# A change to a kernel

A Trainium2 kernel in raw Bass. Each change is traced through the code before it is run; then its result is given, and at the end why.

## The inputs

From the reference program:

~~~python
D_MODEL = 1024
BATCH = 1
SEQ = 256
DEPTH = 2
N_HEADS = 8
HEAD_DIM = 64
QK_WIDTH = 2 * N_HEADS * HEAD_DIM
V_WIDTH = N_HEADS * 2 * HEAD_DIM
Q_BLOCK = 128
ATTN_SCALE = HEAD_DIM ** -0.5
CONV_WIDTH = 31
D_FF = 3584
N_EXPERTS = 8
TOP_K = 2
PLE_DIM = 256
N_EVEN = (DEPTH + 1) // 2
N_ODD = DEPTH // 2
NORM_EPS = 1e-6
LN_EPS = 1e-5
kernel_name = 'hybrid_diffattn_conformer_moe_ple'
~~~

The reference program's inputs, by name, type and shape:

~~~text
x: float32 [1, 256, 1024]
p: float32 [2, 1, 256, 256]
mix_norm_g: float32 [2, 1024]
ffn_norm_g: float32 [2, 1024]
attn_w_qkv: float32 [1, 1024, 3072]
attn_w_o: float32 [1, 1024, 1024]
attn_g_q: float32 [1, 2, 64]
attn_g_k: float32 [1, 2, 64]
attn_lam_q1: float32 [1, 64]
attn_lam_k1: float32 [1, 64]
attn_lam_q2: float32 [1, 64]
attn_lam_k2: float32 [1, 64]
attn_g_sub: float32 [1, 128]
conv_w_pw1: float32 [1, 1024, 2048]
conv_b_pw1: float32 [1, 2048]
conv_w_dw: float32 [1, 31, 1024]
conv_b_dw: float32 [1, 1024]
conv_ln_g: float32 [1, 1024]
conv_ln_b: float32 [1, 1024]
conv_w_pw2: float32 [1, 1024, 1024]
conv_b_pw2: float32 [1, 1024]
ffn_w_gate: float32 [1, 1024, 3584]
ffn_w_up: float32 [1, 1024, 3584]
ffn_w_down: float32 [1, 3584, 1024]
moe_w_router: float32 [1, 1024, 8]
moe_b_router: float32 [1, 8]
moe_w_gate: float32 [1, 8, 1024, 3584]
moe_w_up: float32 [1, 8, 1024, 3584]
moe_w_down: float32 [1, 8, 3584, 1024]
ple_w_proj: float32 [2, 256, 1024]
ple_norm_g: float32 [2, 1024]
ple_gate_norm_g: float32 [2, 1024]
ple_w_gate: float32 [2, 1024, 1024]
~~~

## The kernel

This version passes the check below. Parts that the changes do not touch are left out, as marked.

~~~python
from contextlib import ExitStack
import concourse.bass as bass
from concourse import mybir
F32 = mybir.dt.float32
F32R = mybir.dt.float32r
I32 = mybir.dt.int32
ACT = mybir.ActivationFunctionType
ALU = mybir.AluOpType
AX = mybir.AxisListType.X
P = 128
CW = 512
UNIT = 2 * CW
N_CONSTS = 12
N_LATE = 6
PE_BLOCKS = [0, 1, 2, 3]
DVE_BLOCKS = [4, 5, 6, 7]
RING = 14
SPLIT = 4
def program(nc, x, p, mix_norm_g, ffn_norm_g, attn_w_qkv, attn_w_o, attn_g_q, attn_g_k,
# ... lines 20 to 24 left out
    _, S, D = x.shape
    T = S // P
    KT = D // P
    FF = ffn_w_gate.shape[2]
    STEPS = FF // CW
    NE = moe_w_router.shape[2]
    H = attn_w_o.shape[1] // P
    HD = P // 2
# ... lines 33 to 39 stand in the diff
    assert (T, KT, STEPS, NE, H, NQKV, NO) == (2, 8, 7, 8, 8, 6, 2) and 3 * STEPS * 2 % RING == 0
    EPS, LN_EPS = 1e-6, 1e-5
    NEG = -1e30
    U_QKV = 0
    U_WO = U_QKV + 4 * NQKV
    U_FFN = U_WO + 4 * NO
    JOB = 3 * STEPS * 4
    U_PROJ0 = U_FFN + JOB - 4
    U_GATE0 = U_FFN + JOB + 2
    U_PW1 = U_GATE0 + 4 * NO
    U_PW2 = U_PW1 + 16
    U_MOE = U_PW2 + 4 * NO
# ... lines 52 to 57 left out
    with ExitStack() as ctx:
        def sb(name, shape, dt=F32, to=ctx):
            return to.enter_context(nc.sbuf_tensor(name, shape, dt))
        def sem(name):
            return ctx.enter_context(nc.semaphore(name))
# ... lines 63 to 65 left out
        xres = sb("residual", [P, T, D])
        ident = sb("identity", [P, P])
        iota = sb("iota", [P, P])
# ... lines 69 to 77 left out
        jpos = sb("job_positions", [P, T, NCOL])
        jgate = sb("job_gates", [P, T, NCOL])
        jtab = sb("job_table", [1, 16], I32)
        def overlay(*specs):
            with ExitStack() as phase:
                return [sb(name, shape, dt, phase) for name, shape, dt in specs]
        hhi, = overlay(("h_rows_hi", [P, T, D], F32R))
        xn = sb("normed", [P, T, D])
        ahi, alo = overlay(("act_hi", [P, KT, S], F32R), ("act_lo", [P, KT, S], F32R))
        prob, amix, amixT, ident_r, mask_r = overlay(("prob", [P, 3, 2, 3 * P], F32), ("mixed_prob", [P, 2, 3 * P], F32),
                                    ("mixed_prob_T", [P, 2, 3 * P], F32),
                                    ("identity_r", [P, P], F32R), ("mask_r", [P, P], F32R))
        xehi, xelo, hlo = overlay(("job_act_hi", [P, KT, P], F32R), ("job_act_lo", [P, KT, P], F32R),
                                  ("h_rows_lo", [P, T, D], F32R))
        sb("act_region", [P, 2 * KT * S])
        v_sb, qT, kT, lamv = overlay(("values", [P, T, D], F32), ("q_T", [P, H, S], F32),
                                     ("k_T", [P, H, S], F32), ("lambda_vectors", [P, 4, HD], F32))
        sg, hid, hThi, hTlo, ysb, sel, selg, selT = overlay(
            ("silu_gate", [P, T, CW], F32), ("hidden", [P, T, CW], F32),
# ... lines 97 to 102 stand in the diff
        emb, _, sgm, gbc, pThi, pTlo = overlay(
            ("embedding", [P, T, D], F32), ("beside_hidden_T", [P, D], F32), ("gate_sigmoid", [P, T, CW], F32),
            ("norm_row", [P, D], F32), ("p_T_hi", [P, 2, S], F32R), ("p_T_lo", [P, 2, S], F32R))
        _, pnat = overlay(("before_p_rows", [P, 5 * D], F32), ("p_rows", [P, T, 2 * P], F32))
        sb("stage_region", [P, KT * (TAPS - 1 + S) + 2 * KT * S])
        NDIAG = 8
        def diag(n):
            at = CW + n % 4 * P
            return xn[:, n % NDIAG // 4, at:at + P]
        ps = ctx.enter_context(nc.psum_tensor("psum", [P, 8, CW], F32))
# ... lines 113 to 127 left out
        piece_in = [sem(f"piece_in{i}") for i in range(RING)]
        hi_done = sem("hi_done")
        lo_done = sem("lo_done")
        unit_used = sem("unit_used")
# ... lines 132 to 174 left out
        silu_done = sem("silu_done")
        h_done = sem("h_done")
        hT_ready = sem("hT_ready")
        hThi_done = sem("hThi_done")
        hTlo_done = sem("hTlo_done")
# ... lines 180 to 204 left out
        log_ready = sem("logits_ready")
        r_step = sem("router_exp")
        rm_done = sem("route_mask_done")
        cnt_ready = sem("counts_ready")
        tab_done = sem("job_table_done")
        hf_done = sem("h_rows_done")
        hhi_done = sem("h_rows_hi_done")
# ... lines 212 to 217 stand in the diff
        selT_done = sem("one_hot_T_done")
        y_done = sem("y_done")
        sc_ready = sem("scatter_ready")
        sc_done = sem("scatter_added")
        dve_seq = sem("dve_seq")
        act_seq = sem("act_seq")
        out_ready = sem("out_ready")
        stored = sem("stored")
# ... lines 226 to 233 stand in the diff
            def to(self, n):
                while self.next < n:
                    self.one(self.next, self.j)
                    self.next += 1
        class Order:
            def __init__(self, eng, s):
                self.eng, self.s, self.n = eng, s, 0
            def add(self, ins):
                ins.then_inc(self.s, 1)
                self.n += 1
                return self.n
            def wait(self, n):
                self.eng.wait_ge(self.s, n)
            def step(self, ins):
                self.wait(self.add(ins))
        def raw(u):
            return ring[:, (u // 2) % RING, (u % 2) * UNIT:(u % 2 + 1) * UNIT]
        block = ctx.enter_context(nc.Block())
        @block.sync
        def _(sp):
            def load(piece, src, j, kt=4):
                slot = piece % RING
                if piece >= RING:
                    sp.wait_ge(lo_done, after(2 * (piece - RING) + 2, JOB, j))
                dst = ring[:, slot, :].rearrange("p (t n) -> p t n", t=kt)
                sp.dma_start(dst, src).then_inc(piece_in[slot], 16)
# ... lines 260 to 263 left out
            def feed_forward(first, wg, wu, wd, j=None, proj=None):
                def rows(at, s):
# ... lines 266 to 268 left out
                at = first
# ... lines 270 to 281 left out
            for t in range(T):
                sp.dma_start(xres[:, t, :], x[0, t * P:(t + 1) * P, :]).then_inc(x_in, 16)
            tap_rows = conv_w_dw[0].rearrange("k (c n) -> (k c) n", n=P)
            for i in range(2):
                sp.dma_start(stage_t[i], tap_rows[i * TAPROWS:(i + 1) * TAPROWS, :]).then_inc(consts_in, 16)
            sp.wait_ge(consts_in, 16 * N_CONSTS)
# ... lines 288 to 291 left out
            feed_forward(U_FFN // 2, ffn_w_gate[0], ffn_w_up[0], ffn_w_down[0],
                         proj=ple_w_proj[0])
            for c in range(NO):
                columns((U_GATE0 + 4 * c) // 2, ple_w_gate[0], c)
            for i, c in enumerate((0, 2, 1, 3)):
                columns((U_PW1 + 4 * i) // 2, wpw1, c)
            for c in range(NO):
# ... lines 299 to 305 stand in the diff
                                           for w in (moe_w_gate, moe_w_up, moe_w_down)), j)
            load(U_PROJ1 // 2, ple_w_proj[1].rearrange("(t p) n -> p t n", p=P), jobs, 2)
            for c in range(NO):
                columns((U_GATE1 + 4 * c) // 2, ple_w_gate[1], c, jobs)
            for c in range(NO):
                for t in range(T):
                    sp.wait_ge(out_ready, T * c + t + 1)
                    sp.dma_start(out[0, t * P:(t + 1) * P, c * CW:(c + 1) * CW],
                                 xres[:, t, c * CW:(c + 1) * CW]).then_inc(stored, 16)
            sp.wait_ge(stored, 16 * NO * T)
        @block.gpsimd
        def _(pool):
            pool.memset(ident[:, :], 0.0).then_inc(pool_seq, 1)
# ... lines 319 to 329 left out
            for i, src in enumerate((attn_lam_q1, attn_lam_k1, attn_lam_q2, attn_lam_k2)):
                pool.dma_start(lamv[:, i, :], src.broadcast_to([P, HD])).then_inc(late_in, 16)
            pool.dma_start(wr[:, :, :], moe_w_router[0].rearrange("(t p) e -> p t e", p=P)).then_inc(late_in, 16)
            pool.dma_start(rbias[:, :], moe_b_router.broadcast_to([P, NE])).then_inc(late_in, 16)
            def embedding_inputs(i):
                pool.dma_start(pnat[:, :, :], p[i, 0].rearrange("(t p) d -> p t d", p=P)).then_inc(p_in, 16)
                pool.dma_start(gbc[:, :], ple_norm_g[i:i + 1, :].broadcast_to([P, D])).then_inc(p_in, 16)
# ... lines 337 to 339 left out
            pool.dma_start(cT[:, 0:4, 0:2 * P], conv_b_pw2[0:1, :].rearrange("a (c n) -> a c n", c=4)
                           .broadcast_to([P, 4, 2 * P])).then_inc(b_in, 16)
            pool.wait_ge(alo_done, 24)
            pool.dma_start(ysb[:, :], ffn_norm_g[1:2, :].broadcast_to([P, D])).then_inc(g_in, 16)
# ... lines 344 to 346 left out
        def _(pe):
            def wait_unit(u, j):
                pe.wait_ge(lo_done, after(u + 1, JOB, j))
# ... lines 350 to 353 left out
            def linear_unit(u, i, banks, tiles, j=None, ah=ahi, al=alo):
                wait_unit(u, j)
                s = u % SPLIT
                for k in range(2):
                    kt = 2 * i + k
                    cols = slice(k * CW, (k + 1) * CW)
                    for t in range(tiles):
                        rows = slice(t * P, (t + 1) * P)
                        last = three(ps[:, banks + t, :], ah[:, kt, rows], al[:, kt, rows],
                                     whi[:, s, cols], wlo[:, s, cols], kt == 0, kt == KT - 1)
                last.then_inc(unit_used, 1)
            def transpose_half(src, half, banks=4):
                for b in range(2):
                    bank = banks + 2 * half + b
                    for k in range(2):
                        for t in range(T):
                            kt = 4 * half + 2 * b + k
                            at = k * S + t * P
                            last = pe.transpose(ps[:, bank, at:at + P], src[:, t, kt * P:(kt + 1) * P],
                                                ident[:, :])
                    last.then_inc(tp_ready, 1)
# ... lines 375 to 387 left out
            def hidden_transpose(n, tiles, j):
                pe.wait_ge(h_done, after(n, STEPS, j))
                for t in range(tiles):
                    for k in range(4):
                        last = pe.transpose(ps[:, 2 // (3 - tiles) + t, k * P:(k + 1) * P],
                                            hid[:, t, k * P:(k + 1) * P], ident[:, :])
                last.then_inc(hT_ready, 1)
            def down(u, n, s, tiles, j, side=lambda place: None):
                pe.wait_ge(hTlo_done, after(n, STEPS, j))
                for i in range(4):
                    half = i // 2
                    wait_unit(u + i, j)
                    for k in range(2):
                        kt = 2 * (i % 2) + k
                        cols = slice(k * CW, (k + 1) * CW)
# ... lines 403 to 515 left out
            def p_project(u, j, i):
                pe.wait_ge(pTlo_done, i + 1)
                for k in range(2):
                    wait_unit(u + k, j)
                    s = (u + k) % SPLIT
                    for t in range(T):
                        if j is None and k == 0 and t == 1:
                            pe.wait_ge(hTlo_done, STEPS)
                        for half in range(2):
                            rows, cols = slice(t * P, (t + 1) * P), slice(half * CW, (half + 1) * CW)
                            last = three(ps[:, 2 * t + half, :], pThi[:, k, rows], pTlo[:, k, rows],
# ... lines 527 to 549 left out
            for c in range(4):
                pe.wait_ge(chunk_free, C_PW1 + c - 1)
                for i in range(4):
# ... lines 553 to 556 left out
                    for k in range(2):
                        kt = 2 * i + k
                        for b in range(4):
                            cols = slice(k * CW + b * P, k * CW + (b + 1) * P)
                            bank, at = 2 * (c % 2) + b // 2, (b % 2) * S
                            last = three(ps[:, bank, at:at + S], whi[:, u % SPLIT, cols],
                                         wlo[:, u % SPLIT, cols], ahi[:, kt, :], alo[:, kt, :],
                                         kt == 0 and b % 2 == 0, kt == KT - 1, skip_group_check=True)
                    last.then_inc(unit_used, 1)
                    if c == 0 and i == 1:
                        x_transpose(3, 1)
                if c == 0:
                    pe.wait_ge(rdiag_done, 1)
                    for t in range(T):
                        last = pe.matmul(ps[:, 4, t * P:(t + 1) * P], ones[:, :],
                                         xn[:, 0, S + t * P:S + (t + 1) * P], start=True, stop=True)
                    last.then_inc(rbc_ready, 1)
# ... lines 574 to 582 left out
            for n, ch in enumerate(PE_BLOCKS + DVE_BLOCKS):
# ... lines 584 to 587 left out
                last = pe.matmul(ps[:, 0, 0:S], ones[:, :], cy[:, ch, :], start=n == 0, stop=n == KT - 1)
            last.then_inc(mean_ready, 1)
            for b in range(KT):
                pe.wait_ge(csq_done, b // 4 + 1)
                last = pe.matmul(ps[:, 3, 0:S], ones[:, :], csq[:, b, :], start=b == 0, stop=b == KT - 1)
            last.then_inc(var_ready, 1)
            linear(U_PW2, C_PW2, NO, 5, update=4)
            x_transpose(4, 1)
            for t in range(T):
                rows = slice(t * P, (t + 1) * P)
                for kt in range(KT):
                    pe.wait_ge(alo_done, 24 + kt // 2 + 1)
                    for a in (ahi, alo):
                        last = pe.matmul(ps[:, 0, 2 * t * NE:2 * (t + 1) * NE], a[:, kt, rows], wr2[:, kt, :],
                                         start=kt == 0 and a is ahi, stop=kt == KT - 1 and a is alo)
            last.then_inc(log_ready, 1)
# ... lines 604 to 611 left out
            def gather(bank):
                for k in range(4):
                    kt = 4 * (bank - 2) + k
                    cols = slice(kt * P, (kt + 1) * P)
                    for t in range(T):
                        pe.matmul(ps[:, bank, k * P:(k + 1) * P], hhi[:, t, cols], sel[:, t, :],
                                  start=t == 0, stop=False)
                        last = pe.matmul(ps[:, bank, k * P:(k + 1) * P], hlo[:, t, cols], sel[:, t, :],
                                         start=False, stop=t == T - 1)
                last.then_inc(xe_ready, 1)
            pe.wait_ge(hlo_done, T)
            pe.wait_ge(sel_done, 1)
# ... lines 624 to 636 stand in the diff
                        gather(2)
                    if place == STEPS + 1:
                        gather(3)
                    if place == STEPS + 4:
                        scatter(0)
                def scatter(half):
# ... lines 643 to 649 stand in the diff
                feed_forward(U_MOE, STEPS, 1, j, side, xehi, xelo)
                scatter(1)
            pe.wait_ge(hf_done, 2 * T)
            pe.wait_ge(xelo_done, 2 * small_jobs + 2)
            for half in range(2):
                transpose_half(xn, half, 0)
            pe.wait_ge(alo_done, 4 * 7 + 4)
            with pe.If(small_jobs < jobs):
# ... lines 658 to 664 stand in the diff
            x_transpose(5, 1)
            p_project(U_PROJ1, jobs, 1)
            gate(U_GATE1, 8, jobs, lambda c: None)
        @block.scalar
        def _(act):
            def split_hi(u, j):
                act.wait_ge(piece_in[(u // 2) % RING],
                            after(16 * (u // 2 // RING + 1), 16 * (JOB // 2 // RING), j))
                if u >= SPLIT:
                    act.wait_ge(unit_used, after(u - SPLIT + 1, JOB, j))
                act.activation(whi[:, u % SPLIT, :], raw(u), ACT.Copy).then_inc(hi_done, 1)
            split = Splitter(split_hi)
            own = Order(act, act_seq)
            rows = [(V_MIX, mix_norm_g, 16), (V_FFN, ffn_norm_g, 16), (V_PLEG, ple_gate_norm_g, 16),
# ... lines 679 to 683 left out
            for at, src in ((V_GQ, attn_g_q), (V_GK, attn_g_k)):
                act.dma_start(kT[at:at + 1, 0, 0:P], src.rearrange("l c n -> l (c n)")).then_inc(consts_in, 16)
            act.dma_start(kT[V_GSUB:V_GSUB + 1, 0, 0:P], attn_g_sub).then_inc(consts_in, 16)
            def square_half(r, half):
                act.wait_ge(x_half, 2 * (r - 1) + half + 1)
                cols = slice(half * CW, (half + 1) * CW)
                act.activation(xn[:, 0, cols], xres[:, 0, cols], ACT.Square,
                               accum_out=ssq[:, 2 * half:2 * half + 1]).then_inc(ssq_a, 1)
            def root(r):
                act.wait_ge(sum_done, r)
                act.activation(std, ssum, ACT.Sqrt, bias=eps, scale=1.0 / D).then_inc(std_done, 1)
            def hi_half(tp, half, gain, banks=4):
                for b in range(2):
                    act.wait_ge(tp_ready, tp + 2 * half + b + 1)
                    for k in range(2):
                        kt = 4 * half + 2 * b + k
                        ins = act.activation(ahi[:, kt, :], ps[:, banks + 2 * half + b, k * S:(k + 1) * S],
                                             ACT.Copy, scale=gain(kt))
                    ins.then_inc(ahi_done, 1)
# ... lines 703 to 705 left out
            act.activation(xn[:, 0, :], xres[:, 0, :], ACT.Square, accum_out=ssum[:, 0:1]).then_inc(first_a, 1)
            act.wait_ge(first_a, 1)
            act.wait_ge(first_d, 1)
            act.activation(std, ssum, ACT.Sqrt, bias=eps, scale=1.0 / D).then_inc(first_std, 1)
# ... lines 710 to 712 left out
            def qk_transposed(c):
                act.wait_ge(qkT_ready, c + 1)
                dst, gain = (qT, V_GQ) if c < 2 else (kT, V_GK)
                for t in range(T):
                    ins = act.activation(dst[:, 4 * (c % 2):4 * (c % 2) + 4, t * P:(t + 1) * P],
                                         ps[:, 4 + t, :].rearrange("p (h n) -> p h n", h=4), ACT.Copy,
                                         scale=vecs[:, gain:gain + 1])
                ins.then_inc(qkT_done, 1)
            for c in range(NQKV):
                q = U_QKV + 4 * c + 3
                pair = ps[:, 2 * (c % 2):2 * (c % 2) + 2, :]
                if c < 4:
                    split.to(q + 4)
                    act.wait_ge(unit_used, q + 1)
                    if c:
                        act.wait_ge(qk_ssq, c)
                    act.activation(xn[:, :, CW:D], pair, ACT.Square).then_inc(qk_sq, 1)
# ... lines 730 to 733 left out
                else:
                    split.to(q + 4)
                    act.wait_ge(unit_used, q + 1)
                    act.activation(v_sb[:, :, (c - 4) * CW:(c - 3) * CW], pair, ACT.Copy).then_inc(v_done, 1)
            act.activation(ident_r[:, :], ident[:, :], ACT.Copy)
            act.activation(mask_r[:, :], mask[:, :], ACT.Copy).then_inc(mask_r_done, 1)
            act.wait_ge(late_in, 16 * N_LATE)
            act.activation(wr2[:, :, 0:NE], wr[:, :, :], ACT.Copy).then_inc(wr_done, 1)
            act.wait_ge(lam_part, 1)
            act.activation(lamexp, lamsum, ACT.Exp).then_inc(lam_part, 1)
            def exps(h):
# ... lines 745 to 747 left out
                for t in range(T):
                    for c in range(2):
                        i = 4 * (h % 3) + 2 * t + c
                        keys = slice(0, P) if t == 0 else slice(P, 3 * P)
                        ins = act.activation(prob[:, h % 3, c, keys], ps[:, 2 * (h % 2) + c, keys], ACT.Exp,
# ... lines 753 to 819 left out
            def embed_root(i, u_proj, j):
                act.wait_ge(unit_used, after(u_proj + 2, JOB, j))
                for t in range(T):
                    ins = act.activation(emb[:, t, :], ps[:, 2 * t:2 * t + 2, :].rearrange("p b n -> p (b n)"),
# ... lines 824 to 861 left out
            act.activation(xn[:, 1, S:2 * S], ps[:, 4, 0:S], ACT.Copy).then_inc(rbc_done, 1)
            def sigmoids(cc):
                act.wait_ge(glu_in, cc + 1)
                for b in range(4):
                    ch = 4 * cc + b
                    ins = act.activation(csq[:, b, :], csq[:, b, :], ACT.Sigmoid,
                                         bias=vecs[:, V_BPW1 + KT + ch:V_BPW1 + KT + ch + 1])
                ins.then_inc(glu_sig, 1)
            def diagonals(first, n):
                for m in range(first, n):
# ... lines 872 to 874 left out
                    at = k * KT + PE_BLOCKS[i]
                    act.activation(diag(m), ident[:, :], ACT.Copy, scale=taps[:, at:at + 1]).then_inc(diag_done, 1)
# ... lines 877 to 893 left out
            act.activation(xn[:, 0, 0:S], ps[:, 0, 0:S], ACT.Copy, scale=1.0 / D).then_inc(mean_done, 1)
# ... lines 895 to 898 left out
            act.wait_ge(var_ready, 1)
            act.activation(xn[:, 0, CW:CW + S], ps[:, 3, 0:S], ACT.Sqrt, bias=lneps,
                           scale=1.0 / D).then_inc(cstd_done, 1)
            for b in range(KT):
                act.wait_ge(cn_done, b // 2 + 1)
                act.activation(csq[:, b, :], cy[:, b, :], ACT.Silu, bias=vecs[:, V_LNB + b:V_LNB + b + 1],
                               scale=vecs[:, V_LNG + b:V_LNG + b + 1]).then_inc(cs_done, 1)
# ... lines 906 to 916 stand in the diff
            for t in range(T):
                act.wait_ge(hf_done, t + 1)
                act.activation(hhi[:, t, :], hrow[:, t, :], ACT.Copy).then_inc(hhi_done, 1)
            act.wait_ge(r_step, 1)
            act.activation(small[:, 140:142], small[:, 138:140], ACT.Exp).then_inc(r_step, 1)
            def gather_hi(n, j):
                for b in range(2):
                    act.wait_ge(xe_ready, after(n + b + 1, 2, j))
# ... lines 925 to 935 stand in the diff
                        act.wait_ge(selT_ready, j + 1)
                        act.activation(selT[:, :], ps[:, 3, 0:S], ACT.Copy).then_inc(selT_done, 1)
                split.j, split.next = j, U_MOE + 4
                u = feed_forward(U_MOE, STEPS, 1, j, side)
                gather_hi(2, j)
                for half in range(2):
                    split.to(u + 6 + half)
                    act.wait_ge(unit_used, after(u + 2 * half + 2, JOB, j))
                    act.activation(ysb[:, half * CW:(half + 1) * CW], ps[:, 4 + 2 * half, :],
                                   ACT.Copy).then_inc(y_done, 1)
# ... lines 946 to 955 left out
            act.activation(pThi[:, :, :], ps[:, 0, :].rearrange("p (k n) -> p k n", k=2),
                           ACT.Copy).then_inc(pThi_done, 1)
# ... lines 958 to 969 left out
        def _(dve):
            def split_lo(u, j):
                dve.wait_ge(hi_done, after(u + 1, JOB, j))
                dve.tensor_tensor(wlo[:, u % SPLIT, :], raw(u), whi[:, u % SPLIT, :].bitcast(F32),
                                  ALU.subtract).then_inc(lo_done, 1)
            split = Splitter(split_lo)
            own = Order(dve, dve_seq)
            def square_half(r, half):
                cols = slice(half * CW, (half + 1) * CW)
# ... lines 979 to 988 left out
            def lo_half(m, half, gain, banks=4):
                for b in range(2):
                    dve.wait_ge(ahi_done, 4 * m + 2 * half + b + 1)
                    for k in range(2):
                        kt = 4 * half + 2 * b + k
                        src = ps[:, banks + 2 * half + b, k * S:(k + 1) * S]
                        if gain is None:
                            ins = dve.tensor_tensor(alo[:, kt, :], src, ahi[:, kt, :].bitcast(F32), ALU.subtract)
                        else:
                            ins = dve.scalar_tensor_tensor(alo[:, kt, :], src, gain(kt),
                                                           ahi[:, kt, :].bitcast(F32), ALU.mult, ALU.subtract)
                    ins.then_inc(alo_done, 1)
            def add_half(half, q, banks, r):
                dve.wait_ge(unit_used, q + 1)
                cols = xres[:, :, half * CW:(half + 1) * CW]
                dve.tensor_tensor(cols, cols, ps[:, banks:banks + 2, :], ALU.add).then_inc(x_half, 1)
# ... lines 1005 to 1211 left out
            own.wait(n)
            dve.sem_inc(rdiag_done, 1)
            own.step(dve.memset(cT[:, :, 0:TAPS - 1], 0.0))
            def glu_scale(cc):
                dve.wait_ge(unit_used, U_PW1 + 8 * cc + 8)
# ... lines 1217 to 1222 left out
                dve.sem_inc(chunk_free, 2)
            def glu(cc):
# ... lines 1225 to 1230 left out
                own.wait(n)
                dve.sem_inc(glu_done, 1)
# ... lines 1233 to 1241 left out
            for k in range(TAPS):
                for ch in DVE_BLOCKS:
# ... lines 1244 to 1248 left out
                    own.wait(last_of[ch])
                    ins = dve.scalar_tensor_tensor(cy[:, ch, :], src, w, cy[:, ch, :], ALU.mult, ALU.add)
                    if k < TAPS - 1:
                        last_of[ch] = own.add(ins)
                    else:
                        ins.then_inc(conv_done, 1)
            dve.wait_ge(mean_done, 1)
            for b in range(2):
                dve.tensor_tensor(cy[:, 4 * b:4 * b + 4, :], cy[:, 4 * b:4 * b + 4, :],
                                  xn[:, 0:1, 0:S].broadcast_to([P, 4, S]), ALU.subtract).then_inc(cent_done, 1)
            dve.wait_ge(cstd_done, 1)
            own.step(dve.reciprocal(xn[:, 1, 0:S], xn[:, 0, CW:CW + S]))
            for b in range(4):
                dve.tensor_tensor(cy[:, 2 * b:2 * b + 2, :], cy[:, 2 * b:2 * b + 2, :],
                                  xn[:, 1:2, 0:S].broadcast_to([P, 2, S]), ALU.mult).then_inc(cn_done, 1)
            for b in range(4):
                dve.wait_ge(ahi_done, 20 + b + 1)
                dve.tensor_tensor(alo[:, 2 * b:2 * b + 2, :], csq[:, 2 * b:2 * b + 2, :],
                                  ahi[:, 2 * b:2 * b + 2, :].bitcast(F32), ALU.subtract).then_inc(alo_done, 1)
            dve.wait_ge(b_in, 16)
            for t in range(T):
                row4 = xres[:, t, :].rearrange("p (a n) -> p a n", a=4)
                n = own.add(dve.tensor_tensor(row4, row4, cT[:, 0:4, 0:2 * P], ALU.add))
            own.wait(n)
            q = U_PW2 + 3
            split.to(q + 4)
            add_half(0, q, 0, 4)
# ... lines 1276 to 1284 stand in the diff
            lo_half(6, 1, vec(V_FFN + KT))
            root(4)
            dve.wait_ge(g_in, 16)
            for t in range(T):
                dve.scalar_tensor_tensor(hrow[:, t, :], xres[:, t, :], rstd[:, t:t + 1], ysb[:, :],
                                         ALU.mult, ALU.mult).then_inc(hf_done, 1)
            m12, g12 = small[:, 128:132], small[:, 132:136]
            pick = small[:, 112:128].rearrange("p (t e) -> p t e", t=T)
            tmp = selT[:, :].rearrange("p (i n) -> p i n", n=16)
            e3 = lambda i: tmp[:, i, :].rearrange("p (t e) -> p t e", t=T)
            back, oh1, oh2, cand, l2 = e3(0), e3(1), e3(2), e3(3), e3(4)
# ... lines 1296 to 1299 left out
            for part in range(2):
                for t in range(T):
                    at = (2 * t + part) * NE
# ... lines 1303 to 1305 left out
                own.wait(n)
# ... lines 1307 to 1316 left out
            dve.sem_inc(rm_done, 1)
            dve.tensor_tensor(small[:, 138:140], m12[:, 2:4], m12[:, 0:2], ALU.subtract).then_inc(r_step, 1)
            for t in range(T):
                dve.wait_ge(hhi_done, t + 1)
                dve.tensor_tensor(hlo[:, t, :], hrow[:, t, :], hhi[:, t, :].bitcast(F32),
                                  ALU.subtract).then_inc(hlo_done, 1)
# ... lines 1323 to 1326 left out
            own.step(dve.tensor_tensor(oh1, oh1, row(g12[:, 0:2]), ALU.mult))
            own.step(dve.tensor_tensor(oh2, oh2, row(g12[:, 2:4]), ALU.mult))
            pos8, gate8 = e3(10), e3(11)
            own.step(dve.tensor_tensor(gate8, oh1, oh2, ALU.add))
            FAR = 10000.0
            dve.wait_ge(cnt_ready, 1)
            own.step(dve.tensor_scalar(pos8, ps[:, 1, 0:2 * NE].rearrange("p (t e) -> p t e", t=T), FAR, None, ALU.add))
            own.step(dve.tensor_tensor(pos8, pos8, pick, ALU.mult))
            own.step(dve.tensor_scalar(pos8, pos8, -FAR, None, ALU.add))
            dve.tensor_copy(jgate[:, :, 0:1], gate8[:, :, 0:1])
# ... lines 1337 to 1377 stand in the diff
            for i, (v, _) in enumerate(rows_of):
                n = own.add(dve.tensor_tensor(grid(1 + i), hot, by_expert(v), ALU.mult))
            own.wait(n)
# ... lines 1381 to 1392 stand in the diff
                for b in range(2):
                    dve.wait_ge(xehi_done, after(n + b + 1, 2, j))
                    dve.tensor_tensor(xelo[:, 4 * b:4 * b + 4, :],
                                      ps[:, 2 + b, :].rearrange("p (k n) -> p k n", k=4),
# ... lines 1397 to 1405 stand in the diff
                        one_hot(bass.ds(j + 1, 1))
                split.j, split.next = j, U_MOE + 4
                u = feed_forward(U_MOE, STEPS, 1, j, side)
                gather_lo(2, j)
                for k in range(4):
                    half, t = k // 2, k % 2
                    if k != 1:
                        split.to(u + (6, 6, 7, 8)[k])
                    dve.wait_ge(sc_ready, 4 * j + k + 1)
                    cols = xres[:, t, half * CW:(half + 1) * CW]
                    dve.tensor_tensor(cols, cols, ps[:, 5 + 2 * t, :], ALU.add).then_inc(sc_done, 1)
            dve.wait_ge(xe_ready, 2 * small_jobs + 2)
# ... lines 1418 to 1423 left out
            with dve.If(small_jobs < jobs):
                with dve.Fori(small_jobs, jobs) as j:
                    split.j, split.next = j, U_MOE + 4
                    u = feed_forward(U_MOE, STEPS, T, j, lambda place, u: None)
                    for half in range(2):
                        split.to(u + 2 * half + 5)
                        dve.wait_ge(unit_used, after(u + 2 * half + 2, JOB, j))
                        for t in range(T):
                            cols = xres[:, t, half * CW:(half + 1) * CW]
                            dve.scalar_tensor_tensor(cols, ps[:, 4 + 2 * half + t, :], jgate[:, t, bass.ds(j, 1)],
# ... lines 1434 to 1440 stand in the diff
                              pThi[:, :, :].bitcast(F32), ALU.subtract).then_inc(pTlo_done, 1)
            for half in range(2):
                lo_half(8, half, vec(V_PLEG + KT))
            for half in range(2):
                square_half(5, half)
            split.to(U_GATE1 + 4)
            root(5)
# ... lines 1448 to 1471 left out
~~~

## The check

Each version is built for the chip and then run in the instruction-level simulator with its race detector on. The run must end, and the outputs must be finite and agree with the reference within bounds. A version can fail by a data race, a semaphore race, a deadlock, NaN or inf, wrong values, a read of memory that it has not written, or a refusal by the build. The simulator fills memory that was never written with NaN and refuses most reads of bytes that still belong to an earlier tile.

## Change 1, to the kernel above

~~~diff
--- before.py
+++ after.py
@@ -33,7 +33,8 @@
     TAPS = conv_w_dw.shape[1]
     NQKV = attn_w_qkv.shape[2] // CW
     NO = D // CW
-    MAXFULL = (2 * S) // (P + 1)
+    LIGHT = P // 2
+    HW = CW // 2
     MAXJOBS = NE + 1
     NCOL = MAXJOBS + 1
     LAM0 = 0.2
@@ -97,6 +98,10 @@
             ("hidden_T_hi", [P, T, CW], F32R), ("hidden_T_lo", [P, T, CW], F32R),
             ("expert_out", [P, D], F32), ("one_hot", [P, T, P], F32R),
             ("one_hot_gated", [P, T, P], F32), ("one_hot_gated_T", [P, S], F32))
+        _, hTf, _, lanes = overlay(("before_hidden_T", [P, 2 * T * CW], F32), ("hidden_T", [P, 2, P], F32),
+                                   ("between", [P, 2 * T * CW - 2 * P + D + 2 * T * P + S], F32),
+                                   ("paired_lanes", [P, P], F32))
+        xe = sg[:, 1, :].rearrange("p (k n) -> p k n", k=KT)
         hrow, = overlay(("h_rows", [P, T, D], F32))
         cT, cy, csq = overlay(("conv_in_T", [P, KT, TAPS - 1 + S], F32), ("conv_out_T", [P, KT, S], F32),
                               ("conv_square", [P, KT, S], F32))
@@ -212,6 +217,8 @@
         hlo_done = sem("h_rows_lo_done")
         sel_done = sem("one_hot_done")
         xe_ready = sem("gather_ready")
+        xe_done = sem("gather_done")
+        selg_done = sem("one_hot_gated_done")
         xehi_done = sem("gather_hi_done")
         xelo_done = sem("gather_lo_done")
         selT_ready = sem("one_hot_T_ready")
@@ -226,8 +233,9 @@
         def after(n, per, j):
             return n if j is None else j * per + n
         def job_counts(eng):
-            return (eng.snap(eng.value_load(jtab[0:1, NCOL:NCOL + 1], min_val=NE - MAXFULL, max_val=NE + 1)),
-                    eng.snap(eng.value_load(jtab[0:1, NCOL + 1:NCOL + 2], min_val=NE, max_val=MAXJOBS)))
+            return (eng.snap(eng.value_load(jtab[0:1, NCOL:NCOL + 1], min_val=1, max_val=NE)),
+                    eng.snap(eng.value_load(jtab[0:1, NCOL + 1:NCOL + 2], min_val=2, max_val=MAXJOBS - 1)),
+                    eng.snap(eng.value_load(jtab[0:1, NCOL + 2:NCOL + 3], min_val=NE, max_val=MAXJOBS)))
         class Splitter:
             def __init__(self, one):
                 self.next, self.one, self.j = 0, one, None
@@ -299,7 +307,7 @@
                 columns((U_PW2 + 4 * c) // 2, wpw2, c)
             feed_forward(U_MOE // 2, moe_w_gate[0, 0], moe_w_up[0, 0], moe_w_down[0, 0])
             sp.wait_ge(tab_done, 1)
-            _, jobs = job_counts(sp)
+            _, _, jobs = job_counts(sp)
             with sp.Fori(1, jobs) as j:
                 e = sp.snap(sp.value_load(jtab[0:1, bass.ds(j, 1)], min_val=0, max_val=NE - 1))
                 feed_forward(U_MOE // 2, *(w[0, bass.ds(e, 1), :, :].rearrange("a k n -> (a k) n")
@@ -624,13 +632,80 @@
             gather(2)
             gather(3)
             pe.wait_ge(tab_done, 1)
-            small_jobs, jobs = job_counts(pe)
-            with pe.Fori(0, small_jobs) as j:
+            light_jobs, small_jobs, jobs = job_counts(pe)
+            def select_transpose(j):
+                pe.wait_ge(selg_done, j + 1)
+                for t in range(T):
+                    last = pe.transpose(ps[:, 3, t * P:(t + 1) * P], selg[:, t, :], ident[:, :])
+                last.then_inc(selT_ready, 1)
+            with pe.Fori(0, light_jobs) as j:
+                def light_unit(u, lhs, bank, at, first, last, **kw):
+                    slot = (u // 2) % RING
+                    pe.wait_ge(piece_in[slot], after(16 * (u // 2 // RING + 1), 16 * (JOB // 2 // RING), j))
+                    for k in range(2):
+                        for half in range(2):
+                            rows = slice(half * LIGHT, (half + 1) * LIGHT)
+                            cols = slice(k * CW + half * HW, k * CW + (half + 1) * HW)
+                            ins = pe.matmul(ps[rows, bank, at:at + HW], lhs(k, half), raw(u)[:, cols],
+                                            start=first and k == 0, stop=last and k == 1, **kw)
+                    ins.then_inc(lo_done, 1)
+                def light_linear(u, bank, i):
+                    light_unit(u + i, lambda k, half: xe[:, 2 * i + k, :], bank, 0, i == 0, i == 3)
+                def light_transpose(n):
+                    pe.wait_ge(h_done, after(n, STEPS, j))
+                    for f in range(2):
+                        last = pe.transpose(ps[:, 1, f * P:(f + 1) * P], hid[:, 0, f * P:(f + 1) * P], ident[:, :])
+                    last.then_inc(hT_ready, 1)
+                def light_down(u, n, s):
+                    pe.wait_ge(hThi_done, after(n, STEPS, j))
+                    for i in range(4):
+                        tile_half = i % 2
+                        light_unit(u + i, lambda k, half: hTf[:, k, tile_half * LIGHT:(tile_half + 1) * LIGHT],
+                                   4, (i // 2) * HW, s == 0 and i == 0, s == STEPS - 1 and i % 2 == 1,
+                                   skip_group_check=True)
+                pe.sem_inc(unit_used, JOB)
+                pe.wait_ge(xe_done, 2 * j + 2)
+                pe.wait_ge(xelo_done, 2 * j + 2)
+                u = U_MOE
+                for s in range(STEPS):
+                    n = STEPS + s
+                    pe.wait_ge(silu_done, after(n, STEPS, j))
+                    for i in range(4):
+                        light_linear(u, 0, i)
+                        if i == 1 and s:
+                            light_transpose(n)
+                    u += 4
+                    if s:
+                        if s == 1:
+                            pe.wait_ge(sc_done, 4 * j + 4)
+                        light_down(u, n, s - 1)
+                        u += 4
+                    else:
+                        pe.wait_ge(hThi_done, after(n, STEPS, j))
+                        pe.wait_ge(hTlo_done, after(n, STEPS, j))
+                    if s == 2:
+                        select_transpose(j)
+                    for i in range(4):
+                        light_linear(u, 1, i)
+                    u += 4
+                pe.wait_ge(selT_done, j + 1)
+                pe.wait_ge(sel_done, j + 2)
+                gather(2)
+                light_transpose(2 * STEPS)
+                gather(3)
+                light_down(u, 2 * STEPS, STEPS - 1)
+                pe.wait_ge(y_done, 2 * j + 2)
+                for t in range(T):
+                    for half in range(2):
+                        rows = slice(half * LIGHT, (half + 1) * LIGHT)
+                        pe.matmul(ps[:, (5, 7, 6, 4)[2 * t + half], :], selT[rows, t * P:(t + 1) * P],
+                                  ysb[rows, 0:CW], start=True, stop=True).then_inc(sc_ready, 1)
+            with pe.Fori(light_jobs, small_jobs) as j:
                 def side(place):
+                    if place == 0:
+                        pe.wait_ge(sc_done, 4 * j + 4)
                     if place == 2:
-                        for t in range(T):
-                            last = pe.transpose(ps[:, 3, t * P:(t + 1) * P], selg[:, t, :], ident[:, :])
-                        last.then_inc(selT_ready, 1)
+                        select_transpose(j)
                     if place == STEPS:
                         pe.wait_ge(selT_done, j + 1)
                         pe.wait_ge(sel_done, j + 2)
@@ -643,7 +718,7 @@
                     pe.wait_ge(y_done, 2 * j + (half + 1))
                     for t in range(T):
                         if half:
-                            pe.wait_ge(sc_done, 4 * j + (t + 1))
+                            pe.wait_ge(sc_done, 4 * j + (t + 5))
                         pe.matmul(ps[:, 5 + 2 * t, :], selT[:, t * P:(t + 1) * P],
                                   ysb[:, half * CW:(half + 1) * CW], start=True, stop=True).then_inc(sc_ready, 1)
                 pe.wait_ge(xelo_done, 2 * j + 2)
@@ -658,7 +733,7 @@
                 with pe.Fori(small_jobs, jobs) as j:
                     def full_side(place):
                         if place == 0:
-                            pe.wait_ge(sc_done, 4 * j)
+                            pe.wait_ge(sc_done, 4 * j + 4)
                     feed_forward(U_MOE, STEPS, T, j, full_side)
             p_transpose(1, 0)
             x_transpose(5, 0)
@@ -906,11 +981,9 @@
                 if b % 2:
                     act.wait_ge(cs_done, b + 1)
                     act.activation(ahi[:, b - 1:b + 1, :], csq[:, b - 1:b + 1, :], ACT.Copy).then_inc(ahi_done, 1)
-            q = U_PW2 + 7
-            split.to(q + 2)
+            split.to(U_MOE)
             square_half(4, 0)
             hi_half(20, 0, vec(V_FFN + KT))
-            split.to(q + 4)
             square_half(4, 1)
             hi_half(20, 1, vec(V_FFN + KT))
             root(4)
@@ -925,11 +998,44 @@
                     act.activation(xehi[:, 4 * b:4 * b + 4, :],
                                    ps[:, 2 + b, :].rearrange("p (k n) -> p k n", k=4),
                                    ACT.Copy).then_inc(xehi_done, 1)
+            def gather_light(n, j):
+                for b in range(2):
+                    act.wait_ge(xe_ready, after(n + b + 1, 2, j))
+                    act.activation(xe[:, 4 * b:4 * b + 4, :],
+                                   ps[:, 2 + b, :].rearrange("p (k n) -> p k n", k=4)[:, :, 0:LIGHT],
+                                   ACT.Copy).then_inc(xe_done, 1)
+            gather_light(0, None)
             gather_hi(0, None)
+            act.wait_ge(tab_done, 1)
+            light_jobs, small_jobs, jobs = job_counts(act)
+            with act.Fori(0, light_jobs) as j:
+                def hidden_T(n):
+                    act.wait_ge(hT_ready, after(n, STEPS, j))
+                    act.activation(hTf[:, :, :], ps[:, 1, 0:2 * P].rearrange("p (f n) -> p f n", f=2),
+                                   ACT.Copy).then_inc(hThi_done, 1)
+                act.sem_inc(hi_done, JOB)
+                u = U_MOE
+                for s in range(STEPS):
+                    n = STEPS + s
+                    if s:
+                        hidden_T(n)
+                    act.wait_ge(lo_done, after(u + 4, JOB, j))
+                    act.wait_ge(h_done, after(n, STEPS, j))
+                    act.activation(sg[:, 0, 0:HW], ps[:, 0, 0:HW], ACT.Silu).then_inc(silu_done, 1)
+                    if s == 2:
+                        act.wait_ge(selT_ready, j + 1)
+                        act.activation(selT[:, :], ps[:, 3, 0:S], ACT.Copy).then_inc(selT_done, 1)
+                    u += 12 if s else 8
+                hidden_T(2 * STEPS)
+                gather_light(2, j)
+                gather_hi(2, j)
+                for half in range(2):
+                    act.wait_ge(lo_done, after(u + 2 * half + 2, JOB, j))
+                    act.activation(ysb[:, half * HW:(half + 1) * HW], ps[:, 4, half * HW:(half + 1) * HW],
+                                   ACT.Copy).then_inc(y_done, 1)
+            split.j, split.next = light_jobs, U_MOE
             split.to(U_MOE + 4)
-            act.wait_ge(tab_done, 1)
-            small_jobs, jobs = job_counts(act)
-            with act.Fori(0, small_jobs) as j:
+            with act.Fori(light_jobs, small_jobs) as j:
                 def side(place, u):
                     if place == 2:
                         split.to(u + 8)
@@ -1276,9 +1382,8 @@
             dve.sem_inc(chunk_free, 1)
             square_half(4, 0)
             q += 4
-            split.to(q + 2)
+            split.to(U_MOE)
             lo_half(6, 0, vec(V_FFN + KT))
-            split.to(q + 4)
             add_half(1, q, 2, 4)
             dve.sem_inc(chunk_free, 1)
             square_half(4, 1)
@@ -1337,41 +1442,50 @@
             own.step(dve.tensor_copy(jpos[:, :, 0:1], pos8[:, :, 0:1]))
             def one_hot(col):
                 for t in range(T):
-                    dve.tensor_scalar(sel[:, t, :], iota[:, :], jpos[:, t, col], None, ALU.is_equal)
-                    ins = dve.tensor_scalar(selg[:, t, :], iota[:, :], jpos[:, t, col], jgate[:, t, col],
+                    ins = dve.tensor_scalar(sel[:, t, :], iota[:, :], jpos[:, t, col], None, ALU.is_equal)
+                ins.then_inc(sel_done, 1)
+            def one_hot_gated(col, slots):
+                for t in range(T):
+                    ins = dve.tensor_scalar(selg[:, t, :], slots[:, :], jpos[:, t, col], jgate[:, t, col],
                                             ALU.is_equal, ALU.mult)
-                ins.then_inc(sel_done, 1)
+                ins.then_inc(selg_done, 1)
             one_hot(slice(0, 1))
-            over, full, upto, shift, before, column = (tmp[:, 5 + i, 0:NE] for i in (0, 1, 2, 3, 7, 8))
+            count, key, rank, column = (tmp[:, 5 + i, 0:NE] for i in range(4))
+            above = tmp[:, 9, :].rearrange("p (c e) -> p c e", c=2)
             trow = tmp[:, 14, :]
-            iota_e, over0, n_small = iota[:, 0:NE], over[:, 0:1], trow[:, NCOL:NCOL + 1]
-            rest = tmp[:, 15, 0:1]
-            own.step(dve.tensor_scalar(over, ps[:, 1, 2 * NE:3 * NE], P + 0.5, None, ALU.is_gt))
-            own.step(dve.memset(trow, 0.0))
-            own.step(dve.tensor_copy(full, over))
-            own.step(dve.memset(full[:, 0:1], 0.0))
-            own.step(dve.tensor_copy(upto, full))
-            for d in (1, 2, 4):
-                own.step(dve.tensor_copy(shift, upto))
-                own.step(dve.tensor_tensor(upto[:, d:NE], shift[:, d:NE], shift[:, 0:NE - d], ALU.add))
-            own.step(dve.tensor_tensor(before, upto, full, ALU.subtract))
-            own.step(dve.tensor_scalar(rest, upto[:, NE - 1:NE], -1.0, float(NE), ALU.mult, ALU.add))
-            own.step(dve.tensor_tensor(n_small, rest, over0, ALU.add))
-            own.step(dve.tensor_scalar(trow[:, NCOL + 1:NCOL + 2], over0, float(NE), None, ALU.add))
-            own.step(dve.scalar_tensor_tensor(rest, rest, 1.0, over0, ALU.add, ALU.mult))
-            own.step(dve.tensor_scalar(rest, rest, -1.0, None, ALU.add))
-            own.step(dve.scalar_tensor_tensor(column, before, 2.0, iota_e, ALU.mult, ALU.subtract))
-            own.step(dve.scalar_tensor_tensor(column, column, n_small, full, ALU.add, ALU.mult))
-            own.step(dve.tensor_tensor(column, column, before, ALU.subtract))
-            own.step(dve.tensor_tensor(column, column, iota_e, ALU.add))
+            heavy = tmp[:, 15, 0:2]
+            n_light, n_small, n_jobs = (trow[:, NCOL + i:NCOL + i + 1] for i in range(3))
+            iota_e = iota[:, 0:NE]
+            own.step(dve.tensor_copy(count, ps[:, 1, 2 * NE:3 * NE]))
+            own.step(dve.tensor_scalar(count[:, 0:1], count[:, 0:1], -float(LIGHT), None, ALU.add))
             dve.wait_ge(hf_done, T)
+            dve.memset(trow, 0.0)
+            own.step(dve.scalar_tensor_tensor(key, count, float(NE), iota_e, ALU.mult, ALU.add))
             NJ = NCOL - 1
             grid = lambda i: ysb[:, i * P:i * P + NJ * NE].rearrange("p (c e) -> p c e", e=NE)
             by_expert = lambda v: v.unsqueeze(1).broadcast_to([P, NJ, NE])
-            hot, is_rest = grid(0), ysb[:, P - NJ:P]
-            own.step(dve.tensor_tensor(hot, iota[:, 1:NCOL].unsqueeze(2).broadcast_to([P, NJ, NE]),
+            larger = ysb[:, 0:NE * NE].rearrange("p (e o) -> p e o", o=NE)
+            n = own.add(dve.tensor_tensor(larger, key.unsqueeze(1).broadcast_to([P, NE, NE]),
+                                          key.unsqueeze(2).broadcast_to([P, NE, NE]), ALU.is_gt))
+            dve.tensor_scalar(above[:, 0, :], count, P + 0.5, None, ALU.is_gt)
+            n1 = own.add(dve.tensor_scalar(above[:, 1, :], count, LIGHT + 0.5, None, ALU.is_gt))
+            n2 = own.add(dve.tensor_scalar(n_jobs, count[:, 0:1], 0.5, float(NE), ALU.is_gt, ALU.add))
+            own.wait(n)
+            dve.reduce_sum(rank, larger, AX)
+            own.wait(n1)
+            own.step(dve.reduce_sum(heavy, above, AX))
+            own.step(dve.tensor_scalar(heavy[:, 0:1], heavy[:, 0:1], 1.0, None, ALU.max))
+            own.step(dve.scalar_tensor_tensor(heavy[:, 1:2], heavy[:, 0:1], 1.0, heavy[:, 1:2], ALU.add, ALU.max))
+            own.wait(n2)
+            dve.tensor_tensor(n_light, n_jobs, heavy[:, 1:2], ALU.subtract)
+            own.step(dve.tensor_tensor(n_small, n_jobs, heavy[:, 0:1], ALU.subtract))
+            own.step(dve.scalar_tensor_tensor(column, rank, -1.0, n_jobs.broadcast_to([P, NE]), ALU.mult, ALU.add))
+            dve.tensor_scalar(oh1[:, :, 0:1], pos8[:, :, 0:1], LIGHT - 0.5, None, ALU.is_gt)
+            hot = grid(0)
+            own.step(dve.tensor_tensor(hot, iota[:, 2:NCOL + 1].unsqueeze(2).broadcast_to([P, NJ, NE]),
                                        by_expert(column), ALU.is_equal))
-            own.step(dve.tensor_scalar(is_rest, iota[:, 1:NCOL], rest, None, ALU.is_equal))
+            dve.tensor_scalar(pos8[:, :, 0:1], pos8[:, :, 0:1], -float(LIGHT), None, ALU.add)
+            own.step(dve.tensor_tensor(gate8[:, :, 0:1], gate8[:, :, 0:1], oh1[:, :, 0:1], ALU.mult))
             rows_of = [(iota_e, trow[:, 1:NCOL])]
             for t in range(T):
                 rows_of += [(pos8[:, t, :], jpos[:, t, 1:NCOL]), (gate8[:, t, :], jgate[:, t, 1:NCOL])]
@@ -1381,12 +1495,6 @@
             for i, (_, dst) in enumerate(rows_of):
                 n = own.add(dve.reduce_sum(dst, grid(1 + i), AX))
             own.wait(n)
-            for t in range(T):
-                own.step(dve.tensor_scalar(rest, pos8[:, t, 0:1], -float(P), None, ALU.add))
-                own.step(dve.scalar_tensor_tensor(jpos[:, t, 1:NCOL], is_rest, rest, jpos[:, t, 1:NCOL],
-                                                  ALU.mult, ALU.add))
-                own.step(dve.scalar_tensor_tensor(jgate[:, t, 1:NCOL], is_rest, gate8[:, t, 0:1],
-                                                  jgate[:, t, 1:NCOL], ALU.mult, ALU.add))
             own.step(dve.tensor_copy(jtab[0:1, :], trow[0:1, :]))
             dve.sem_inc(tab_done, 1)
             def gather_lo(n, j):
@@ -1397,9 +1505,36 @@
                                       xehi[:, 4 * b:4 * b + 4, :].bitcast(F32),
                                       ALU.subtract).then_inc(xelo_done, 1)
             gather_lo(0, None)
-            small_jobs, jobs = job_counts(dve)
+            light_jobs, small_jobs, jobs = job_counts(dve)
+            for i in range(2):
+                n = own.add(dve.tensor_copy(lanes[:, i * LIGHT:(i + 1) * LIGHT], iota[:, 0:LIGHT]))
+            own.wait(n)
+            dve.sem_inc(sc_done, 4)
+            with dve.Fori(0, light_jobs) as j:
+                dve.sem_inc(hTlo_done, STEPS)
+                one_hot_gated(bass.ds(j, 1), lanes)
+                u = U_MOE + 8
+                for s in range(STEPS):
+                    n = STEPS + s + 1
+                    dve.wait_ge(silu_done, after(n, STEPS, j))
+                    dve.wait_ge(lo_done, after(u, JOB, j))
+                    dve.wait_ge(hT_ready, after(n - 1, STEPS, j))
+                    dve.tensor_tensor(hid[:, 0, 0:HW], sg[:, 0, 0:HW], ps[:, 1, 0:HW], ALU.mult).then_inc(h_done, 1)
+                    if s == 3:
+                        dve.wait_ge(selT_ready, j + 1)
+                        one_hot(bass.ds(j + 1, 1))
+                    u += 12
+                gather_lo(2, j)
+                for k in range(4):
+                    t, half = k // 2, k % 2
+                    dve.wait_ge(sc_ready, 4 * j + k + 1)
+                    cols = xres[:, t, :].rearrange("p (h o n) -> p h o n", h=2, o=2)[:, :, half, :]
+                    dve.tensor_tensor(cols, cols, ps[:, (5, 7, 6, 4)[k], :].rearrange("p (h n) -> p h n", h=2),
+                                      ALU.add).then_inc(sc_done, 1)
+            split.j, split.next = light_jobs, U_MOE
             split.to(U_MOE + 4)
-            with dve.Fori(0, small_jobs) as j:
+            with dve.Fori(light_jobs, small_jobs) as j:
+                one_hot_gated(bass.ds(j, 1), iota)
                 def side(place, u):
                     if place == 3:
                         dve.wait_ge(selT_ready, j + 1)
@@ -1434,7 +1569,7 @@
                                                      cols, ALU.mult, ALU.add).then_inc(sc_done, 1)
                     split.to(U_MOE + JOB + 4)
             split.j, split.next = jobs, U_MOE + 4
-            dve.wait_ge(sc_done, jobs * 4)
+            dve.wait_ge(sc_done, jobs * 4 + 4)
             dve.sem_inc(x_half, 2)
             dve.wait_ge(pThi_done, 2)
             dve.tensor_tensor(pTlo[:, :, :], ps[:, 0, :].rearrange("p (k n) -> p k n", k=2),
~~~

### Trace

1. Hunks in order.
- Constants: `MAXFULL` goes; `LIGHT` = 64, `HW` = 256.
- New overlay `hTf`, `lanes` in the stage region; `xe` is a view of `sg[:, 1, :]`, shape [128, 8, 64].
- Semaphores `xe_done`, `selg_done`; `job_counts` returns three values.
- PE: new light loop (matmuls on `raw(u)`, banks 0, 1, 4, scatter to 5, 7, 6, 4); `sc_done` waits move up by 4.
- ACT: MoE pre-split delayed; `gather_light`, light loop writing `hTf`, `sg`, `selT`, `ysb`.
- DVE: `one_hot` split in two; new job table; `lanes` filled; light loop; `sc_done` +4.

2. Layout, fp32 words per partition. Old overlay: `sg` 0–1024, `hid` 1024–2048, `hThi` 2048–3072, `hTlo` 3072–4096, `ysb` 4096–5120, `sel` 5120–5376, `selg` 5376–5632, `selT` 5632–5888. New: `hTf` 2048–2304, `between` = 2048−256+1024+512+256 = 3584, so `lanes` 5888–6016. The region holds 8·(30+256)+4096 = 6384 words, so both fit. `hTf` aliases `hThi`; each name is written before it is read under that name (`hidden_T` writes `hTf`, `light_down` reads after `hThi_done`).

3. Semaphore totals per job (JOB = 84). Light PE units: s=0 has 8, s=1..6 have 12 each, the last down 4: 84 increments of `lo_done`. `unit_used` +84 (PE), `hi_done` +84 (ACT), `hTlo_done` +7 (DVE), `silu_done`, `h_done`, `hT_ready`, `hThi_done` +7 each. These match a small job. `sc_done` +4 per job plus 4 once; final wait `jobs * 4 + 4` agrees. SP's slot reuse waits on `lo_done`, now raised by the last matmul of each unit, and matmuls complete in program order. No deadlock shows.

4. Operand legality. `light_unit` uses fp32 `xe`/`hTf` as lhsT [128, 64] and `raw(u)` as moving, N = 256, output partitions 0–63 or 64–127; `split_hi` reads `raw` as plain data and DVE subtracts it from a `.bitcast(F32)` view; the declaration of `ring` is left out. The scatter uses `selT[rows]` and `ysb[rows]` both starting at partition 0 or 64, into four different banks (5, 7, 6, 4), so row tiles do not share a bank. Legal.

5. Written-bits in bank 4. Only `s == 0 and i == 0` starts, once per partition half; the two halves cover different quadrants. Columns 256–511 (i=2) then find cleared bits and overwrite, as the Trainium skill, PSUM page, states for a matmul without the first flag. Later steps accumulate. Bank 1 is reused by `light_transpose(n)` after `h_done ≥ n`, and the up matmuls restart it only after `hThi_done ≥ n` (waited in `light_down`). DVE's read of bank 1 waits `lo_done` at u = U_MOE+8+12s, the end of the up units. Closed.

6. Banks 2 and 3, the gather. ACT runs `gather_light` then `gather_hi` on the same banks; DVE `gather_lo` waits `xehi_done`, so it follows both ACT reads in queue order. `select_transpose` at s=2 follows `xelo_done ≥ 2j+2`. `gather(3)` follows `selT_done ≥ j+1`. `gather_light(2, j)` overwrites `xe` after `xe_ready`, which PE raises after all gate and up matmuls of the job. Closed.

7. Bank 4 at the end of a light job. ACT:
`act.wait_ge(lo_done, after(u + 2 * half + 2, JOB, j))` then reads `ps[:, 4, half * HW:(half + 1) * HW]`. Here u = U_MOE+8+72 = U_MOE+80, the last down. For half 0 the wait is U_MOE+82: units 80 and 81 are complete. Units 82 and 83 of `light_down` write `ps[rows, 4, 256:512]` for both partition halves, that is all four quadrants of bank 4. PE issues them after `piece_in` only; no wait on `y_done` comes before them (`pe.wait_ge(y_done, 2 * j + 2)` follows). Is the ACT read of columns 0–255 ordered with those writes? It is not: the read waits only for unit 81, and unit 82 waits for nothing from ACT. The bytes are disjoint, but the Trainium skill, PSUM page, states that two engines on the same bank and quadrant collide whether or not the addresses overlap. The small loop avoids this with separate banks, `ps[:, 4 + 2 * half, :]`. Job 0 is always light (`min_val=1`), so this PE-write against ACT-read occurs in every run: a PSUM bank conflict.

8. `lanes` and `selg`. `lanes` aliases the end of `csq` (cT 2288, cy to 4336, csq to 6384); DVE's last `csq` read comes earlier in its own queue, and DVE has since waited on later instructions of its own (`own.step`), which covers that read. `lanes` writes are waited with `own.wait(n)` before `one_hot_gated`. `selg` for job j+1 is rewritten after DVE has waited `selT_ready ≥ j+1` at s=3. PE reads after `selg_done ≥ j+1`. Closed.

9. Table neighbours on DVE. `dve.memset(trow, 0.0)` carries no increment, and `n_jobs` (inside `trow`) is written later, after `own.step` on the `key` instruction behind it. `above[:, 0, :]` has no increment; `own.wait(n1)` is on the next instruction. `rank` and `oh1[:, :, 0:1]` likewise rely on a stepped successor. The Trainium skill, VectorE page, states that a semaphore or one intervening op removes a stale same-engine read; each case has a waited later instruction. `pos8[:, :, 0:1]` is rewritten after the stepped `hot`. `larger` and `hot` share `ysb` words 0–71; `hot` follows steps after `reduce_sum(rank, ...)`. Closed.

10. Table values. column = n_jobs − rank, matched against iota 2..10 for jobs 1..9, so job = n_jobs − 1 − rank; the largest expert is last. Example: expert 0 has 70 tokens: count 6, n_jobs 9, ranks 0..7 give jobs 8..1. With 60 tokens: count −4, rank 7, n_jobs 8, column 1 matches no job, job 0 covers it. `heavy` bounds give n_light ≥ 1 unless heavy[1] reaches n_jobs, which it cannot: at most 8 counts exceed 64 with n_jobs 9, at most 7 with expert 0's zero or negative count at 8, and 256 tokens with top 2 allow at most 3 counts above 128, so heavy[0]+1 is at most 4. Masking of the remainder gate by `oh1` is consistent.

11. Semaphore shape. `pe.sem_inc(unit_used, JOB)` and `act.sem_inc(hi_done, JOB)` come from the same engines that raise them elsewhere, but as sequencer increments; earlier increments from matmuls may still be in flight. Waiters at values before U_MOE: PE reaches the light loop after `tab_done`, which follows DVE's `add_half` waits on the last PW2 unit, so those are complete. `hTlo_done` +7 per trip is waited as `after(7, 7, j)`, already met by the previous trip. `lo_done` now has two producers, but in separate phases. A semaphore race here is possible, not shown.

12. Weighing. Counts, layout, written-bits and the table close. The fault in step 7 lies on the printed lines and occurs in job 0 of every run: ACT reads bank 4 after unit U_MOE+81 while PE writes units 82 and 83 into the same bank and quadrants with nothing ordering them. It ranks above the possible semaphore race of step 11. The forecast is a data race, a PSUM bank conflict.

Verdict before the run: it fails with a data race (chance of passing: 22 in 100).

### Result

The version failed with a data race.

~~~text
PsumBankConflict: PSUM bank conflict (core 0): Activation READ(psum) and the earlier PE WRITE(psum) both use PSUM bank 4, partitions 0-31, and nothing orders them: the earlier instruction is PE instruction #2889 and engine Activation is only synchronized with PE instructions through #2882.
Prior Instruction I-4169 :  PE Matmult out=[dt.float32@psum_set+2304:[[4096, 64], [1, 256]]] in=[dt.float32@weight_ring_set+9728:[[28672, 128], [1, 256]], dt.float32@hidden_T_set+192:[[256, 128], [1, 64]]] start_tensor_calc=False stop_tensor_calc=True tile_size=(128, 64) tile_position=(0, 0) 
Current Instruction I-7849 : ACT Activation wait:S[lo_done]>=R[Activation_tmp_7846] out=[dt.float32@expert_out_set:[[1024, 128], [1, 256]]] in=[dt.float32@psum_set+2048:[[4096, 128], [1, 256]], 0, 1, 0] func=ActivationFunctionType.Copy  update:S[y_done]++1
~~~

## Trying a fix

Step 7 found this fault: I-7849, the ACT copy of bank 4 for half 0, is synchronized only through PE #2882, while I-4169 (PE #2889) still writes that bank at offset 2304. The copy must wait for the last down unit, `u + 4`, in both halves.

~~~diff
--- before.py
+++ after.py
@@ -1031,5 +1031,5 @@
                 gather_hi(2, j)
                 for half in range(2):
-                    act.wait_ge(lo_done, after(u + 2 * half + 2, JOB, j))
+                    act.wait_ge(lo_done, after(u + 4, JOB, j))
                     act.activation(ysb[:, half * HW:(half + 1) * HW], ps[:, 4, half * HW:(half + 1) * HW],
                                    ACT.Copy).then_inc(y_done, 1)
~~~

With U_MOE+84 counted, units 82 and 83 have completed before either bank 4 copy, and PE's scatter into bank 4 already waits for both `y_done` increments. No count changes. PE issues the last down units without waiting for `y_done`, so no deadlock loop forms. Banks 0, 1, 2 and 3 have handshakes in both directions. The remaining risk is a later fault hidden by the first, such as the handover to the small jobs or numerical error; a pass is likelier. Chance of passing: 77 in 100.

The patched version passed the check.

The run confirms that ordering both copies after the last down unit removes the conflict and that the new wait causes no deadlock; the patched version was not run on a chip. The patch cures the fault: every write of the job's down units into bank 4 has ended before ACT reads it, and the scatter writes there only after both copies. Only the half 0 wait differs, because `u + 2 * half + 2` was already `u + 4` for half 1. It gives up the overlap of the half 0 copy with units 82 and 83. Separate banks for the two halves, in `light_down` and the ACT copy, are another place to mend.

## Why change 1 failed

The rule that decides the case comes from the PSUM page of the Trainium skill, as step 7 cites it: two engines must be ordered per bank and quadrant, not per address. Before the change each output half had its own bank, so a wait for that half's last unit was enough. A chip would be harmed where the two overlap: the same page reports `PSUM_COLLISION` and wrong data for colliding reads.

The trace in hindsight. The forecast was right, and step 7 decided it. Step 5 holds: "DVE's read of bank 1 waits `lo_done` at u = U_MOE+8+12s" is the right value. Two details are false, and neither bears on the verdict. Step 4 reverses the subtraction: `split_lo` subtracts the `.bitcast(F32)` view of `whi` from `raw(u)`. Step 9 says that `larger` and `hot` share words 0–71, but `larger` holds 64 words, so they share words 0–63. Step 4 rested on the left-out declaration of `ring`; the message shows it as float32. The possible semaphore race of step 11 and the unincremented DVE neighbours of step 9 stand unchanged in the patched version, so the checker does not object to them; the check does not run them on a chip.

To carry over. When a change packs two output halves into column ranges of one PSUM bank, check that every ACT or DVE access of one half is ordered, before or after, with every matmul into that bank and quadrant, not only with the matmuls into its own columns. Either the access waits for the matmul, or the matmul waits for the access.
